# A change to a kernel

A Trainium2 kernel in Tile. Each change is traced through the code before it is run; then its result is given, and at the end why.

## The inputs

From the reference program:

~~~python
D_MODEL = 1024
BATCH = 1
SEQ = 512
DEPTH = 1
CHUNK = 64
HGRN_WIDTH = D_MODEL // 2
CONV_WIDTH = D_MODEL - HGRN_WIDTH
HGRN_EXPAND = 128
HGRN_HEADS = HGRN_WIDTH // HGRN_EXPAND
HGRN_HEAD_V = HGRN_WIDTH // HGRN_HEADS
CONV_KERNEL = 31
IN_COLS = 4 * HGRN_WIDTH + 2 * CONV_WIDTH
N_EXPERTS = 16
N_EXPERT_GROUPS = 4
EXPERTS_PER_GROUP = N_EXPERTS // N_EXPERT_GROUPS
TOP_K = 2
D_EXPERT = D_MODEL // 2
ALPHA = (2 * DEPTH) ** 0.25
BETA = (8 * DEPTH) ** -0.25
EPS = 1e-5
kernel_name = "hybrid_hgrn2_conformer_conv_grouped_moe_deepnorm"
_first_inputs = setup_inputs
_narrow_inputs = setup_inputs
~~~

The reference program's inputs, by name, type and shape:

~~~text
x: float32 [1, 512, 1024]
c: float32 [1, 1024]
ada_w: float32 [1, 1024, 6144]
ada_b: float32 [1, 6144]
w_in: float32 [1, 1024, 3072]
b_in: float32 [1, 3072]
hgrn_lb: float32 [1, 512]
hgrn_norm_w: float32 [1, 128]
conv_w: float32 [1, 31, 512]
conv_b: float32 [1, 512]
conv_ln_g: float32 [1, 512]
conv_ln_b: float32 [1, 512]
w_out: float32 [1, 1024, 1024]
b_out: float32 [1, 1024]
ln1_g: float32 [1, 1024]
ln1_b: float32 [1, 1024]
router_w: float32 [1024, 16]
router_bias: float32 [16]
w_gate: float32 [1, 16, 1024, 512]
w_up: float32 [1, 16, 1024, 512]
w_down: float32 [1, 16, 512, 1024]
ln2_g: float32 [1, 1024]
ln2_b: float32 [1, 1024]
~~~

## The kernel

This version passes the check below. Parts that the changes do not touch are left out, as marked.

~~~python
import math
from contextlib import ExitStack
from types import SimpleNamespace
import concourse.bass as bass
import concourse.tile as tile
from concourse import mybir
F32 = mybir.dt.float32
F32R = mybir.dt.float32r
F16 = mybir.dt.float16
BF16 = mybir.dt.bfloat16
I32 = mybir.dt.int32
AF = mybir.ActivationFunctionType
OP = mybir.AluOpType
AX = mybir.AxisListType
ET = mybir.EngineType
PSUM = bass.MemoryType.PSUM
T = 512
D = 1024
# ... lines 19 to 21 left out
EPS = 1e-5
def bcast_rows(ap, n, parts=128):
    return bass.AP(tensor=ap.tensor, offset=ap.offset, ap=[[0, parts], [1, n]])
def router(nc, tc, K, work, psum, lg_ps):
# ... lines 26 to 48 left out
    v.tensor_reduce(gm, gs, axis=AX.X, op=OP.max)
    eq = work.tile([128, 4, 4], F32, name="eq")
    v.tensor_tensor(eq, gs, gm[:, :, None].to_broadcast([128, 4, 4]), op=OP.is_equal)
    v.tensor_tensor(eq, eq, K.gcode[:, None, :].to_broadcast([128, 4, 4]), op=OP.mult)
    v.tensor_reduce(gm, eq, axis=AX.X, op=OP.max)
    v.tensor_tensor(eq, eq, gm[:, :, None].to_broadcast([128, 4, 4]), op=OP.is_equal)
    v.tensor_tensor(sel, sel, eq.rearrange("p t g -> p (t g)")[:, :, None].to_broadcast([128, 16, 4]), op=OP.mult)
# ... lines 56 to 58 left out
    pc = psum.tile([128, 2, 64], F32, name="pc")
# ... lines 60 to 62 left out
    v.tensor_tensor(code, sel3, K.eidx[:, None, :].to_broadcast([128, 4, 16]), op=OP.mult)
    hi = work.tile([128, 4], F32, name="hi")
    v.tensor_reduce(hi, code, axis=AX.X, op=OP.max)
    sel1 = work.tile([128, 4, 16], F32, name="sel1")
    v.tensor_tensor(sel1, code, hi[:, :, None].to_broadcast([128, 4, 16]), op=OP.is_equal)
# ... lines 68 to 70 left out
    v.tensor_reduce(ws[:, 0, :], wv, axis=AX.X, op=OP.add)
    v.tensor_tensor(wv, sel1, sg, op=OP.mult)
    v.tensor_reduce(ws[:, 1, :], wv, axis=AX.X, op=OP.add)
# ... lines 74 to 76 left out
    v.tensor_tensor(ws[:, 0, :], ws[:, 0, :], ws[:, 1, :], op=OP.subtract)
# ... lines 78 to 86 left out
    v.tensor_tensor(K.cnt, cnt, K.ebase, op=OP.subtract)
    pos = work.tile([128, 4, 16], F32, name="pos")
    v.tensor_tensor(pos, car, pc[:, 0, :].rearrange("p (t e) -> p t e", t=4), op=OP.add)
    slot = work.tile([128, 2, 4], F32, name="slot")
    ps_ = work.tile([128, 4, 16], F32, name="ps_")
    v.tensor_tensor(ps_, sel3, pos, op=OP.mult)
    v.tensor_reduce(slot[:, 0, :], ps_, axis=AX.X, op=OP.add)
    v.tensor_tensor(ps_, sel1, pos, op=OP.mult)
    v.tensor_reduce(slot[:, 1, :], ps_, axis=AX.X, op=OP.add)
    v.tensor_tensor(slot[:, 0, :], slot[:, 0, :], slot[:, 1, :], op=OP.subtract)
    v.tensor_copy(K.slot, slot)
    for n, iot, dst, nc_ in ((32, K.iota32, K.dst32, 256), (64, K.iota64, K.dst64, 128)):
# ... lines 99 to 101 left out
        col = work.tile([128, 2, 4], F32, name="col", bufs=2)
        v.tensor_scalar(loi, K.slot, n - 1, None, op0=OP.bitwise_and)
        v.tensor_copy(lo, loi)
        v.tensor_tensor(col, slot, lo, op=OP.subtract)
        pi = psum.tile([128, nc_], F32, name="pi")
        i = 0
        for k in range(2):
            for t in range(4):
                oh = work.tile([128, 128], F16, name="oh", bufs=3)
                v.tensor_scalar(oh, iot, lo[:, k, t:t + 1], None, op0=OP.is_equal)
                rh = work.tile([128, nc_], F16, name=f"rh{n}", bufs=3)
                v.tensor_scalar(rh, K.iotac[:, 0:256:n // 32], col[:, k, t:t + 1], K.tokc[:, k, t:t + 1],
                                op0=OP.is_equal, op1=OP.mult)
                nc.tensor.matmul(pi, oh, rh, start=i == 0, stop=i == 7)
# ... lines 116 to 119 left out
        if n == 32:
            v.scalar_tensor_tensor(dst, pi, K.qm4, pad, op0=OP.add, op1=OP.add)
            v.tensor_scalar(K.idx, dst, 2047, None, op0=OP.bitwise_and)
        else:
            half = work.tile([128, nc_], F32, name="half")
            v.tensor_scalar(half, pi, 0.5, K.hm2, op0=OP.mult, op1=OP.add)
            v.tensor_tensor(dst, half, pad, op=OP.add)
def ident_const(nc, K, C, W):
    v, g = nc.vector, nc.gpsimd
    io = W.tile([128, 128], I32, name="io")
    g.iota(io, pattern=[[1, 128]], base=0, channel_multiplier=-1)
    K.ident = C.tile([128, 128], F32, name="ident")
    v.tensor_scalar(K.ident, io, 0.0, None, op0=OP.is_equal)
    K.rexp = C.tile([128, 4], F32, name="rexp")
    v.memset(K.rexp, -0.5)
def moe_consts(nc, K, C, W):
    v, g = nc.vector, nc.gpsimd
    io = W.tile([128, 128], I32, name="io")
    g.iota(io, pattern=[[1, 128]], base=0, channel_multiplier=-1)
    K.tri = C.tile([128, 128], BF16, name="tri")
    v.tensor_scalar(K.tri, io, 0.0, None, op0=OP.is_gt)
    K.onesb = C.tile([128, 128], BF16, name="onesb")
    v.memset(K.onesb, 1.0)
    io2 = W.tile([128, 256], I32, name="io2")
    g.iota(io2, pattern=[[32, 256]], base=0, channel_multiplier=0)
    K.iota256 = C.tile([128, 256], F16, name="iota256")
    v.tensor_copy(K.iota256, io2)
    K.iotac = K.iota256
    io6 = W.tile([128, 2, 64], I32, name="io6")
    g.iota(io6, pattern=[[0, 2], [1, 64]], base=0, channel_multiplier=0)
    K.iota64 = C.tile([128, 128], F16, name="iota64")
    v.tensor_copy(K.iota64, io6.rearrange("p a b -> p (a b)"))
    io3 = W.tile([128, 4, 32], I32, name="io3")
    g.iota(io3, pattern=[[0, 4], [1, 32]], base=0, channel_multiplier=0)
    K.iota32 = C.tile([128, 128], F16, name="iota32")
    v.tensor_copy(K.iota32, io3.rearrange("p a b -> p (a b)"))
    io4 = W.tile([128, 2, 4], I32, name="io4")
    g.iota(io4, pattern=[[2048, 2], [512, 4]], base=4, channel_multiplier=4)
    K.tokc = C.tile([128, 2, 4], F32, name="tokc")
    v.tensor_copy(K.tokc, io4)
    io5 = W.tile([128, 1], I32, name="io5")
    g.iota(io5, pattern=[[0, 1]], base=0, channel_multiplier=1)
    K.qm4 = C.tile([128, 1], F32, name="qm4")
    K.hm2 = C.tile([128, 1], F32, name="hm2")
    K.pad32 = C.tile([128, 1], F32, name="pad32")
    K.pad64 = C.tile([128, 1], F32, name="pad64")
# ... lines 166 to 170 left out
    v.tensor_scalar(K.pad32, K.pad32, K.qm4, 4096.0, op0=OP.subtract, op1=OP.add)
    v.tensor_scalar(K.pad64, K.pad64, K.hm2, 2048.0, op0=OP.subtract, op1=OP.add)
    K.gcode = C.tile([128, 4], F32, name="gcode")
    K.rank0 = C.tile([128, 16, 4], F32, name="rank0")
    K.eidx = C.tile([128, 16], F32, name="eidx")
    K.ebase = C.tile([128, 16], F32, name="ebase")
# ... lines 177 to 182 left out
    K.rbias = C.tile([128, 16], F32, name="rbias")
    K.wk = C.tile([128, 2, 4], F32, name="wk")
    K.slot = C.tile([128, 2, 4], I32, name="slot_i")
    K.cnt = C.tile([128, 16], I32, name="cnt_i")
def moe_tables(K, C):
    K.idx = C.tile([128, 256], I32, name="idx_i")
    K.dst32 = C.tile([128, 256], I32, name="dst32")
    K.dst64 = C.tile([128, 128], I32, name="dst64")
    K.g2q = C.tile([128, 256], F32, name="g2q")
    K.g2h = C.tile([128, 512], F32, name="g2h")
def moe_loads(nc, K, wp, w_gate, w_up, w_down):
    def load(e):
        gu, dn = [], []
        for k in range(8):
# ... lines 197 to 199 left out
            gu.append(w)
        for f in range(4):
            w = wp.tile([128, 1024], F32, name="wt")
            nc.sync.dma_start(w, w_down[e, f * 128:(f + 1) * 128, :])
            dn.append(w)
        return gu, dn
    return load
def moe(nc, tc, K, work, psum, wload, wpre, u2d, ysd):
    v, g, s, pe = nc.vector, nc.gpsimd, nc.scalar, nc.tensor
    u2q = u2d.rearrange("t (q c) -> (t q) c", q=4)
    W = dict(wpre)
    XE = [work.tile([128, 256], F32, name=f"xe{i}", bufs=1) for i in range(4)]
    HB = [work.tile([128, 256], F32, name=f"hb{i}", bufs=1) for i in range(4)]
    def gather(e, b):
        xg = work.tile([128, 256], F32, name="xg", bufs=6) if b < 2 else XE[b % 4]
        c = e * 16 + b
        g.indirect_dma_start(out=xg, out_offset=None, in_=u2q,
                             in_offset=bass.IndirectOffsetOnAxis(ap=K.idx[:, c:c + 1], axis=0))
        return xg
    def gu(e, b, xgs, hb):
# ... lines 220 to 223 left out
        pt = psum.tile([128, 2, 4, m], F32, name="pt", bufs=2)
        for i, xg in enumerate(xgs):
            for c in range(2):
                pe.transpose(pt[:, c, :, 32 * i:32 * i + 32], xg[:, c * 128:(c + 1) * 128], K.ident)
        xT = work.tile([128, 2, 4, m], F32, name="xT", bufs=2)
        v.tensor_copy(xT, pt)
        pg = psum.tile([128, 2, cw], F32, name="pg", bufs=2)
# ... lines 231 to 236 left out
        sl = work.tile([128, cw], F32, name="sl", bufs=2)
        s.activation(sl, pg[:, 0, :], AF.Silu)
        h = HB[hb][:, :cw]
        v.tensor_tensor(h, pg[:, 1, :], sl, op=OP.mult)
        return e, b, n, hb
    def dn(e, b, n, hb):
# ... lines 243 to 246 left out
        ph = psum.tile([128, n, 128], F32, name="ph", bufs=2)
        for c in range(n):
            pe.transpose(ph[:, c, :], h[:, c * 128:(c + 1) * 128], K.ident)
        hT = work.tile([128, n, 128], F32, name="hT", bufs=2)
        v.tensor_copy(hT, ph)
        dw = 1024 // nt
        po = psum.tile([128, dw], F32, name="po", bufs=2)
        wd = W[e][1]
        for f in range(4):
            j, c = divmod(f, n)
            for q in range(nt):
                pe.matmul(po[m * q:m * q + m, :], hT[:, c, j * m:j * m + m], wd[f][:, dw * q:dw * q + dw],
                          start=f == 0, stop=f == 3)
        o = work.tile([128, dw], F32, name="o", bufs=2)
        v.tensor_tensor(o, po, K.g2q if n == 1 else K.g2h, op=OP.mult)
        dst, c = (K.dst32, e * 16 + b) if n == 1 else (K.dst64, e * 8 + b // 2)
        g.indirect_dma_start(out=ysd.rearrange("r (q c) -> (r q) c", c=dw),
                             out_offset=bass.IndirectOffsetOnAxis(ap=dst[:, c:c + 1], axis=0), in_=o, in_offset=None)
    engines = (ET.PE, ET.Activation, ET.DVE, ET.Pool)
    def extras(e, first, second):
        n_e = nc.values_load(K.cnt[0:1, e:e + 1], engines=engines, min_val=0, max_val=512)
        def level(b, prev, xgs):
            hb = next(i for i in (0, 1) if i != prev[3])
# ... lines 270 to 276 left out
            if nx is None:
# ... lines 278 to 299 left out
def layer_stats(nc, K, work, z, n, tag):
    v = nc.vector
    st = work.tile([128, n // 512, 6], F32, name=tag + "st", bufs=2)
    for i in range(n // 512):
        v.bn_stats(st[:, i, :], z[:, i * 512:(i + 1) * 512])
    mv = work.tile([128, 3], F32, name=tag + "mv", bufs=2)
    v.bn_aggr(mv[:, 0:2], st.rearrange("p a b -> p (a b)"))
    v.tensor_scalar(mv[:, 1:2], mv[:, 1:2], EPS, None, op0=OP.add)
    nc.gpsimd.tensor_tensor(mv[:, 2:3], mv[:, 1:2], K.rexp[:, 0:1], op=OP.pow)
    return mv[:, 0:1], mv[:, 2:3]
def tail(nc, tc, K, work, ysd, out):
    v, g = nc.vector, nc.gpsimd
    rows = []
    for k in range(2):
        for t in range(4):
            r = work.tile([128, 1024], F32, name=f"r{k}", bufs=2)
            nc.sync.dma_start(r, ysd[k * 512 + t * 128:k * 512 + (t + 1) * 128, :])
            rows.append(r)
    for t in range(4):
        z = K.x1a[:, t, :]
        v.scalar_tensor_tensor(z, rows[t], K.wk[:, 0, t:t + 1], z, op0=OP.mult, op1=OP.add)
    for t in range(4):
        z = K.x1a[:, t, :]
        v.scalar_tensor_tensor(z, rows[4 + t], K.wk[:, 1, t:t + 1], z, op0=OP.mult, op1=OP.add)
        mean, rstd = layer_stats(nc, K, work, z, 1024, "f")
        y = work.tile([128, 1024], F32, name="yo", bufs=2)
        v.scalar_tensor_tensor(y, z, mean, K.ln2g, op0=OP.subtract, op1=OP.mult)
        v.scalar_tensor_tensor(y, y, rstd, K.ln2b, op0=OP.mult, op1=OP.add)
        nc.sync.dma_start(out[t * 128:(t + 1) * 128, :], y)
NCH = 8
Q4 = 11
# ... lines 331 to 345 stand in the diff
    cw = W.tile([31, 512], F32, name="cw")
    nc.gpsimd.dma_start(cw, I["conv_w"][0])
# ... lines 348 to 358 stand in the diff
    v.tensor_copy(K.convw.rearrange("p m j -> p (m j)"), pw[:, :124])
    K.nbf = C.tile([128, 4], F32, name="nbf")
    v.tensor_scalar(K.nbf, K.cols[:, 4:8], -1.0, None, op0=OP.mult)
class Views:
    def __init__(self, alloc):
        self.alloc = alloc
    def tile(self, shape, dt, name):
        n = math.prod(shape[1:])
        t = self.alloc()[:shape[0], :n]
        if dt != F32:
            t = t.bitcast(dt)
        if len(shape) == 3:
            t = t.rearrange("p (a b) -> p a b", a=shape[1])
        return t
# ... lines 373 to 382 stand in the diff
        return A.tile([128, 512], F32, name="t2", bufs=T2)
    def q4():
        return A.tile([128, 1024], F32, name="q4", bufs=Q4)
# ... lines 386 to 391 stand in the diff
    CV = Views(lambda: A.tile([128, 512], F32, name="cv", bufs=4))
    crow = V.tile([8, 128], F32, "crow")
    s.dma_start(crow, I["c"].rearrange("o (r c) -> (o r) c", c=128))
    X = K.X
    U = A.tile([128, 16, 512], F32R, name="U")
    ab = I["ada_b"]
    x_t = I["x"].rearrange("(t p) d -> t p d", p=128)
    xns = []
    for t in range(4):
        xt = q4()
        nc.sync.dma_start(xt, x_t[t])
        xns.append(xt)
    def ada_load(part, i, ring):
        k, c0 = i // 2, part * 2048 + (i % 2) * 1024
        w = ring()
        nc.sync.dma_start(w, I["ada_w"][k * 128:(k + 1) * 128, c0:c0 + 1024])
        return w
    def ada_mul(pa, i, w):
        for jj in range(2):
            j = (i % 2) * 2 + jj
            pe.matmul(pa[32 * j:32 * j + 32, :], condr[:, i // 2, :], w[:, jj * 512:(jj + 1) * 512],
                      start=i < 2, stop=i >= 14)
    def ada_bias(part, b_):
        g.dma_start(b_, bass.AP(tensor=ab.tensor, offset=ab.offset + part * 2048, ap=[[512, 4], [0, 32], [1, 512]]))
        return b_
    early = [ada_load(0, i, q4 if i < 7 else w4) for i in range(11)]
    ident_const(nc, K, K.C, V)
    pc = ms()
    pe.transpose(pc[:, :8], crow, K.ident[:8, :8])
    cond = A.tile([128, 8], F32, name="cond")
    s.activation(cond, pc[:, :8], AF.Sigmoid)
    v.tensor_tensor(cond, cond, pc[:, :8], op=OP.mult)
    condr = A.tile([128, 8, 32], F32, name="condr")
    v.tensor_copy(condr, cond[:, :, None].to_broadcast([128, 8, 32]))
    rows, cw = load_smalls(nc, K, CV, I)
    bias1 = ada_bias(0, A.tile([128, 512], F32, name="cv", bufs=4))
    pa = ms()
    for i in range(4):
        ada_mul(pa, i, early[i])
    st = [layer_stats(nc, K, A, xns[0], 1024, "x")]
    for t in range(4):
        if t < 3:
            st.append(layer_stats(nc, K, A, xns[t + 1], 1024, "x"))
        mean, rstd = st[t]
        v.tensor_scalar(xns[t], xns[t], mean, rstd, op0=OP.subtract, op1=OP.mult)
    for k in range(8):
        p = pj()
        for t in range(4):
            pe.transpose(p[:, t * 128:(t + 1) * 128], xns[t][:, k * 128:(k + 1) * 128], K.ident)
        s.activation(X[:, k, :], p, AF.Copy)
        if k < 7:
            ada_mul(pa, 4 + k, early[4 + k])
    for i in range(11, 16):
        early.append(ada_load(0, i, q4 if i < 15 else w4))
    turn_smalls(nc, K, K.C, psum, rows, cw)
    moe_consts(nc, K, K.C, V)
    mix_consts(nc, K, K.C, V)
    for i in range(11, 16):
        ada_mul(pa, i, early[i])
    mrow = t2()
    v.tensor_tensor(mrow, pa, bias1, op=OP.add)
    pm = ms()
    for c in range(4):
        pe.transpose(pm[:, c * 128:(c + 1) * 128], mrow[:, c * 128:(c + 1) * 128], K.ident)
    mcol = A.tile([128, 4, 4], F32, name="mcol")
    v.tensor_copy(mcol, pm.rearrange("p (c j r) -> p c j r", c=4, j=4)[:, :, :, 0])
    v.tensor_scalar(mcol[:, :, 2:4], mcol[:, :, 2:4], 1.0, None, op0=OP.add)
    def modulated(k):
        sh, sc = mcol[:, k % 4, k // 4:k // 4 + 1], mcol[:, k % 4, 2 + k // 4:3 + k // 4]
        s.activation(U[:, k, :], X[:, k, :], AF.Identity, bias=sh, scale=sc)
        v.tensor_scalar(X[:, k, :], X[:, k, :], sc, sh, op0=OP.mult, op1=OP.add)
        v.tensor_tensor(U[:, 8 + k, :], X[:, k, :], U[:, k, :].bitcast(F32), op=OP.subtract)
    w_in, w_out = I["w_in"], I["w_out"]
    srcs = [w_in[st * 256:(st + 1) * 256, gi * 512:(gi + 1) * 512] for gi in (4, 5, 1, 0, 2, 3) for st in range(4)]
    srcs += [w_out[st * 256:(st + 1) * 256, n * 512:(n + 1) * 512] for n in range(2) for st in range(4)]
    raws, parts = {}, {}
    ahead = [26]
    def fetch(i):
        if i < ahead[0] and i not in raws:
            raws[i] = w4().rearrange("p (k n) -> p k n", k=2)
            nc.sync.dma_start(raws[i], srcs[i].rearrange("(k p) n -> p k n", p=128))
    def split(i, eng=None):
        if i < len(srcs) and i not in parts:
            fetch(i)
            if i == 31:
                H, L = (A.tile([128, 1024], F32, name="w4", bufs=W4).bitcast(F32R).rearrange("p (k n) -> p k n", k=2)
                        for _ in range(2))
            else:
                H = A.tile([128, 2, 512], F32R, name="wH", bufs=WB)
                L = A.tile([128, 2, 512], F32R, name="wL", bufs=WB)
            s.activation(H, raws[i], AF.Copy)
            (eng or g).tensor_tensor(L, raws[i], H.bitcast(F32), op=OP.subtract)
            parts[i] = H, L
    def step(i, out, channel_major):
# ... lines 486 to 495 stand in the diff
                    prods = ((U[:, k, sl], H[:, kk, :]), (U[:, k, sl], L[:, kk, :]), (U[:, 8 + k, sl], H[:, kk, :]))
# ... lines 497 to 513 stand in the diff
    split(0)
    modulated(0)
    modulated(1)
    split(1)
    for k in range(2, 8):
        modulated(k)
    ap_ = A.tile([128, 4, 542], F32, name="apad")
    g.memset(ap_[:, :, 0:30], 0.0)
    ca = []
    for m, p in enumerate(project(0, True)):
        t_ = A.tile([128, 512], F32, name="cv", bufs=4)
        s.activation(t_, p, AF.Identity, bias=col(K, "b_in", 16 + m))
        ca.append(t_)
    for m, p in enumerate(project(1, True)):
        sgm = t2()
# ... lines 529 to 535 stand in the diff
    part = [A.tile([128, 512], F32, name="cpart", bufs=4) for _ in range(4)]
    nd = 31 - NACT
    def conv_act(m, j):
        def f():
            pr = part[m] if j == nd else t2()
# ... lines 541 to 546 stand in the diff
            w = K.convw[:, m, j:j + 1]
            if j == 0:
                v.tensor_scalar(acc[m], ap_[:, m, 0:512], w, col(K, "conv_b", m), op0=OP.mult, op1=OP.add)
# ... lines 550 to 579 stand in the diff
        v.scalar_tensor_tensor(q_[h], pq[h], col(K, "b_in", h), sgm, op0=OP.add, op1=OP.mult)
    dec = A.tile([128, 4, NCH], F32, name="dec")
    ext = A.tile([128, 4, 2, NCH], F32, name="ext")
    def decays(h):
        b = bs[h]
        bf = b.rearrange("p c i -> p (c i)")
        nc.sync.dma_start(spill[0, h], bf)
        nc.sync.dma_start(spill[1, h], q_[h])
        nc.sync.dma_start(spill[2, h], kk_[h])
# ... lines 589 to 626 stand in the diff
                          for x in (p, q_[h], SC[h], K.cmask4))
        for t in range(4):
            sl = slice(t * 128, (t + 1) * 128)
            pe.matmul(p5[:, t, :, 1, :], kk_[h][:, sl], q5[:, t, :, 1, :], start=True, stop=True)
            for c in range(2):
                r = t * 128 + c * 64
                pe.matmul(p[64 * c:64 * c + 32, r:r + 32], kk_[h][:, r:r + 32], q_[h][:, r:r + 32], start=True, stop=True)
        for c in range(2):
            v.copy_predicated(m5[:, :, c, 1, :], c5[:, :, c, 1, :], p5[:, :, c, 1, :])
# ... lines 636 to 687 stand in the diff
                      skip_group_check=True)
            for i in range(2):
                c = 2 * t + i
# ... lines 691 to 706 stand in the diff
                                   so[t][:, h * 128:(h + 1) * 128], op0=OP.mult, op1=OP.mult)
        return ha
    def turn(h, ha):
# ... lines 710 to 777 stand in the diff
        ga, be = col(K, "conv_ln_g", m), col(K, "conv_ln_b", m)
# ... lines 779 to 785 stand in the diff
    nc.sync.dma_start(xz, I["x"].rearrange("(t p) d -> p t d", p=128))
    bc = {}
    for nm, src in (("bo", I["b_out"]), ("g1", modd[0:2, :]), ("sh2", modd[2:4, :]), ("sc2", modd[4:6, :]),
# ... lines 789 to 842 stand in the diff
        sl = slice(t * 128, (t + 1) * 128)
        for k in range(8):
            H, L = parts[28 + k // 2]
# ... lines 846 to 851 stand in the diff
            norm2(t - 1)
        if t >= 2:
            logits(t - 2)
    norm2(3)
    logits(2)
    logits(3)
def general(nc, tc, K, A, ms, bad, spill, SC, t2):
    v, g, s, pe = nc.vector, nc.gpsimd, nc.scalar, nc.tensor
    flag = nc.values_load(bad[0:1, 0:1], engines=(ET.PE, ET.Activation, ET.DVE, ET.Pool), min_val=0, max_val=1)
    with tc.If(flag > 0):
        for h in range(4):
            v.memset(SC[h], 0.0)
        for h in range(4):
            bqk = []
            for i in range(3):
                t_ = t2()
                g.dma_start(t_, spill[i, h])
                bqk.append(t_)
            b, q, k = bqk
            for lv in range(7):
                x_ = t2()
                if lv:
# ... lines 874 to 876 left out
                    mid = bv[:, :, 0, n - 1:n].to_broadcast([128, nb, n])
                    v.tensor_tensor(xv[:, :, 1, :], bv[:, :, 1, :], mid, op=OP.subtract)
                    v.tensor_tensor(xv[:, :, 0, :], mid, bv[:, :, 0, :], op=OP.subtract)
                    s.activation(x_, x_, AF.Exp)
                    v.tensor_tensor(xv[:, :, 1, :], xv[:, :, 1, :], qv[:, :, 1, :], op=OP.mult)
                    v.tensor_tensor(xv[:, :, 0, :], xv[:, :, 0, :], kv[:, :, 0, :], op=OP.mult)
                    left = right = x_
                else:
                    left, right = k, q
                p = ms()
                for t in range(4):
                    sl = slice(t * 128, (t + 1) * 128)
                    pe.matmul(p[:, sl], left[:, sl], right[:, sl], start=True, stop=True)
                v.copy_predicated(SC[h].rearrange("p (t j) -> p t j", t=4), K.lmask[:, lv, None, :].to_broadcast([128, 4, 128]),
                                  p.rearrange("p (t j) -> p t j", t=4))
# ... lines 892 to 898 stand in the diff
    v.memset(K.smask.rearrange("p (c i) -> p c i", i=64)[:, :, 0:1], 0.0)
    st = W.tile([128, 3, 128], I32, name="st")
    g.iota(st[:, 0, :], pattern=[[0, 128]], base=0, channel_multiplier=1)
    g.iota(st[:, 1, :], pattern=[[1, 128]], base=0, channel_multiplier=0)
    v.tensor_tensor(st[:, 2, :], st[:, 0, :], st[:, 1, :], op=OP.bitwise_xor)
    lt = W.tile([128, 128], F32, name="lt")
    v.tensor_tensor(lt, st[:, 0, :], st[:, 1, :], op=OP.is_lt)
    K.lmask = C.tile([128, 7, 128], mybir.dt.uint8, name="lmask")
    K.cmask = W.tile([128, 128], F32, name="cmask")
    sh = W.tile([128, 128], I32, name="sh")
    v.tensor_scalar(K.lmask[:, 0, :], st[:, 2, :], 0.0, None, op0=OP.is_equal)
    v.tensor_copy(K.cmask, K.lmask[:, 0, :])
    for lv in range(1, 7):
        v.tensor_scalar(sh, st[:, 2, :], lv - 1, None, op0=OP.logical_shift_right)
        v.scalar_tensor_tensor(K.lmask[:, lv, :], sh, 1.0, lt, op0=OP.is_equal, op1=OP.mult)
        v.tensor_tensor(K.cmask, K.cmask, K.lmask[:, lv, :], op=OP.max)
    K.cmask4 = C.tile([128, 512], mybir.dt.uint8, name="cmask4")
    v.tensor_copy(K.cmask4.rearrange("p (t j) -> p t j", t=4), K.cmask[:, None, :].to_broadcast([128, 4, 128]))
def hybrid(tc, ctx, I, out):
    nc = tc.nc
    K = SimpleNamespace()
    modd = nc.dram_tensor("modd", (8, 512), F32, kind="Internal").ap()
    spill = nc.dram_tensor("spill", (3, 4, 128, 512), F32, kind="Internal").ap()
    u2d = nc.dram_tensor("u2d", (T, D), F32, kind="Internal").ap()
    ysd = nc.dram_tensor("ysd", (2 * T + 64, D), F32, kind="Internal").ap()
    C = ctx.enter_context(tc.tile_pool(name="C", bufs=1))
    K.C = C
    K.X = C.tile([128, 8, 512], F32, name="X")
    with tc.tile_pool(name="ps", bufs=1, space=PSUM) as ps:
        with tc.tile_pool(name="A", bufs=1) as A, tc.manual_schedule():
            mixer(nc, tc, K, I, ps, A, modd, spill, u2d)
    K.x1a = K.X.rearrange("p (t a) n -> p t (a n)", t=4)
    with tc.tile_pool(name="tb", bufs=1) as tb, tc.tile_pool(name="wp", bufs=36) as wp:
        moe_tables(K, tb)
        nc.gpsimd.dma_start(K.g2q, bass.AP(tensor=modd.tensor, offset=modd.offset + 6 * 512, ap=[[256, 4], [0, 32], [1, 256]]))
        nc.gpsimd.dma_start(K.g2h, bass.AP(tensor=modd.tensor, offset=modd.offset + 6 * 512, ap=[[512, 2], [0, 64], [1, 512]]))
        load = moe_loads(nc, K, wp, I["w_gate"][0], I["w_up"][0], I["w_down"][0])
        pre = {0: load(0), 1: load(1)}
        with tc.tile_pool(name="rp", bufs=1, space=PSUM) as rp, tc.tile_pool(name="rw", bufs=1) as rw:
            router(nc, tc, K, rw, rp, [K.lg[:, t, :] for t in range(4)])
        with tc.tile_pool(name="mp", bufs=1, space=PSUM) as mp, tc.tile_pool(name="mw", bufs=1) as mw:
            moe(nc, tc, K, mw, mp, load, pre, u2d, ysd)
    with tc.tile_pool(name="tw", bufs=1) as tw:
        K.ln2g = tw.tile([128, D], F32, name="ln2g")
        K.ln2b = tw.tile([128, D], F32, name="ln2b")
        nc.scalar.dma_start(K.ln2g, bcast_rows(I["ln2_g"], D))
        nc.scalar.dma_start(K.ln2b, bcast_rows(I["ln2_b"], D))
        tail(nc, tc, K, tw, ysd, out)
_INS = ["x", "c", "ada_w", "ada_b", "w_in", "b_in", "hgrn_norm_w", "conv_w", "conv_b", "conv_ln_g", "conv_ln_b",
        "w_out", "b_out", "ln1_g", "ln1_b", "router_w", "router_bias", "w_gate", "w_up", "w_down", "ln2_g", "ln2_b"]
def kernel(**inputs):
    import numpy as _np
    import concourse.bacc as _bacc
    from concourse.bass_utils import run_bass_kernel_spmd as _run
    nc = _bacc.Bacc("TRN2", target_bir_lowering=False, num_devices=1)
    arrays, I = {}, {}
    for name in _INS:
        a = _np.ascontiguousarray(inputs[name])
        arrays[f"in_{name}_dram"] = a
        I[name] = nc.dram_tensor(f"in_{name}_dram", a.shape, mybir.dt.from_np(a.dtype), kind="ExternalInput").ap()
    for name in ("x", "ada_w", "w_in", "w_out"):
        I[name] = I[name][0]
    out = nc.dram_tensor("out_0_dram", (1, T, D), F32, kind="ExternalOutput").ap()
    with tile.TileContext(nc) as tc:
        with ExitStack() as ctx:
            hybrid(tc, ctx, I, out[0])
    r = _run(nc, [arrays], core_ids=[0])
    return r.results[0]["out_0_dram"]
~~~

## The check

Each version is built for the chip and then run in the instruction-level simulator with its race detector on. The run must end, and the outputs must be finite and agree with the reference within bounds. A version can fail by a data race, a semaphore race, a deadlock, NaN or inf, wrong values, a read of memory that it has not written, or a refusal by the build. The simulator fills memory that was never written with NaN and refuses most reads of bytes that still belong to an earlier tile. Tile gives a tile its slot at its first write; tiles of one tag take their slots in the order in which the code first writes them, while other ready work may be reordered; a deadlock over slots is found when the kernel is built.

## Change 1, to the kernel above

~~~diff
--- before.py
+++ after.py
@@ -331,15 +331,14 @@
 T2 = 8
 W4 = 4
 WB = 3
-NACT = 8
-SB = 4
+NACT = 9
 LIM = 80.0
 def load_smalls(nc, K, W, I):
     rows = W.tile([128, 128], F32, name="rows")
     nc.vector.memset(rows, 0.0)
     r = 0
     K.c0 = {}
-    for nm, n in (("b_in", 24), ("conv_b", 4), ("conv_ln_g", 4), ("conv_ln_b", 4)):
+    for nm, n in (("b_in", 24), ("conv_b", 4), ("conv_ln_g", 4), ("conv_ln_b", 4), ("hgrn_norm_w", 1)):
         nc.gpsimd.dma_start(rows[r:r + n, :], I[nm].rearrange("o (r c) -> (o r) c", c=128))
         K.c0[nm] = r
         r += n
@@ -348,11 +347,11 @@
     return rows, cw
 def turn_smalls(nc, K, C, psum, rows, cw):
     v = nc.vector
-    pt = psum.tile([128, 512], F32, name="ms", bufs=4)
+    pt = psum.tile([128, 512], F32, name="ms", bufs=3)
     nc.tensor.transpose(pt[:, :128], rows, K.ident)
     K.cols = C.tile([128, 64], F32, name="cols")
     v.tensor_copy(K.cols, pt[:, :64])
-    pw = psum.tile([128, 512], F32, name="ms", bufs=4)
+    pw = psum.tile([128, 512], F32, name="ms", bufs=3)
     for m in range(4):
         nc.tensor.transpose(pw[:, m * 31:(m + 1) * 31], cw[:, m * 128:(m + 1) * 128], K.ident[:31, :31])
     K.convw = C.tile([128, 4, 31], F32, name="convw")
@@ -373,10 +372,23 @@
 def col(K, nm, i):
     c = K.c0[nm] + i
     return K.cols[:, c:c + 1]
+class Load:
+    def __init__(self, eng, base, per):
+        self.eng, self.base, self.per, self.at = eng, base, per, 0.0
+    def __getattr__(self, name):
+        f = getattr(self.eng, name)
+        def call(out, *a, **k):
+            n = math.prod(out.shape[1:])
+            self.at += 1.0 if "dma" in name else self.base + self.per * n
+            return f(out, *a, **k)
+        return call
 def mixer(nc, tc, K, I, psum, A, modd, spill, u2d):
-    v, g, s, pe = nc.vector, nc.gpsimd, nc.scalar, nc.tensor
+    v, g, s = Load(nc.vector, 0.1, 0.001), Load(nc.gpsimd, 0.1, 0.0022), Load(nc.scalar, 0.2, 0.0008)
+    pe = Load(nc.tensor, 0.0, 0.00042)
     def ms():
-        return psum.tile([128, 512], F32, name="ms", bufs=4)
+        return psum.tile([128, 512], F32, name="ms", bufs=3)
+    def pa_():
+        return psum.tile([128, 512], F32, name="pa", bufs=1)
     def pj():
         return psum.tile([128, 512], F32, name="pj", bufs=4)
     def t2():
@@ -386,6 +398,8 @@
     def q4pair():
         a = [q4() for _ in range(2)]
         return [a[i // 2][:, (i % 2) * 512:(i % 2 + 1) * 512] for i in range(4)]
+    def bb():
+        return A.tile([128, 512], F32, name="bb", bufs=4)
     def w4():
         return A.tile([128, 1024], F32, name="w4", bufs=W4)
     V = Views(t2)
@@ -486,10 +500,10 @@
         split(i + 2)
         fetch(i + 4)
         H, L = parts[i]
-        for kk in range(2):
-            k = (i % 4) * 2 + kk
-            for m in range(4):
-                sl = slice(m * 128, (m + 1) * 128)
+        for m in range(4):
+            sl = slice(m * 128, (m + 1) * 128)
+            for kk in range(2):
+                k = (i % 4) * 2 + kk
                 if channel_major:
                     prods = ((H[:, kk, sl], U[:, k, :]), (H[:, kk, sl], U[:, 8 + k, :]), (L[:, kk, sl], U[:, k, :]))
                 else:
@@ -497,17 +511,20 @@
                 for j, (x, y) in enumerate(prods):
                     pe.matmul(out[m], x, y, start=k == 0 and j == 0, stop=k == 7 and j == 2)
     dve, act = [], []
-    def fill(nd, na):
-        for q, n in ((dve, nd), (act, na)):
-            for _ in range(min(n, len(q))):
-                q.pop(0)()
-    def project(gi, channel_major, between=None, nd=0, na=0):
+    def fill(all_=False):
+        for e in (v, s, g):
+            e.at = max(e.at, pe.at - 8.0)
+        while dve and (all_ or v.at < pe.at):
+            dve.pop(0)()
+        while act and (all_ or (s.at < pe.at and g.at < pe.at)):
+            act.pop(0)()
+    def project(gi, channel_major, between=None):
         out = [pj() for _ in range(4)]
         for st in range(4):
             step(gi * 4 + st, out, channel_major)
             if between:
                 between(st)
-            fill(nd, na)
+            fill()
         return out
     for i in range(4):
         fetch(i)
@@ -529,7 +546,6 @@
         s.activation(sgm, p, AF.Sigmoid, bias=col(K, "b_in", 20 + m))
         v.tensor_tensor(ap_[:, m, 30:542], ca[m], sgm, op=OP.mult)
     b = I["b_in"]
-    g.dma_start(K.nw, bcast_rows(I["hgrn_norm_w"], 128))
     g.dma_start(K.bvo, bass.AP(tensor=b.tensor, offset=b.offset + 1024, ap=[[0, 128], [512, 2], [1, 512]]))
     g.dma_start(K.rbias, bcast_rows(I["router_bias"], 16))
     acc = [A.tile([128, 512], F32, name="cv", bufs=4) for _ in range(4)]
@@ -541,6 +557,7 @@
             s.activation(pr, ap_[:, m, j:j + 512], AF.Copy, scale=K.convw[:, m, j:j + 1])
             if j > nd:
                 g.tensor_tensor(part[m], part[m], pr, op=OP.add)
+        f.m = m
         return f
     def conv_dve(m, j):
         def f():
@@ -550,30 +567,39 @@
             else:
                 v.scalar_tensor_tensor(acc[m], ap_[:, m, j:j + 512], w, acc[m], op0=OP.mult, op1=OP.add)
         return f
+    def conv_sum(m):
+        def f():
+            while act and act[0].m <= m:
+                act.pop(0)()
+            v.tensor_tensor(acc[m], acc[m], part[m], op=OP.add)
+        return f
     for m in range(4):
-        dve += [conv_dve(m, j) for j in range(nd)]
+        dve += [conv_dve(m, j) for j in range(nd)] + [conv_sum(m)]
         act += [conv_act(m, j) for j in range(nd, 31)]
     kk_ = q4pair()
     q_ = q4pair()
     bs = []
-    pf = project(2, True, nd=6, na=2)
+    pf = project(2, True)
+    fa = []
     for h in range(4):
         s.activation(kk_[h], pf[h], AF.Sigmoid, bias=K.nbf[:, h:h + 1], scale=-1.0)
-    fa = []
-    for h in range(4):
         a_ = t2()
         s.activation(a_, pf[h], AF.Abs, bias=col(K, "b_in", 4 + h))
-        f_ = A.tile([128, NCH, 64], F32, name="bb", bufs=4).rearrange("p c i -> p (c i)")
+        f_ = bb()
         v.tensor_scalar(f_, pf[h], col(K, "b_in", 4 + h), 0.0, op0=OP.add, op1=OP.min)
         fa.append((a_, f_))
     def logs(h):
-        a_, f_ = fa[h]
-        s.activation(a_, a_, AF.Exp, scale=-1.0)
-        s.activation(a_, a_, AF.Ln, bias=1.0)
-        v.tensor_tensor(a_, f_, a_, op=OP.subtract)
-        v.tensor_tensor_scan(f_, K.smask, a_, 0.0, op0=OP.mult, op1=OP.add)
-        bs.append(f_.rearrange("p (c i) -> p c i", c=NCH))
-    pq = project(3, True, between=logs, nd=5, na=2)
+        if h:
+            return
+        for a_, f_ in fa:
+            s.activation(a_, a_, AF.Exp, scale=-1.0)
+        for a_, f_ in fa:
+            s.activation(a_, a_, AF.Ln, bias=1.0)
+        for a_, f_ in fa:
+            v.tensor_tensor(a_, f_, a_, op=OP.subtract)
+            v.tensor_tensor_scan(f_, K.smask, a_, 0.0, op0=OP.mult, op1=OP.add)
+            bs.append(f_.rearrange("p (c i) -> p c i", c=NCH))
+    pq = project(3, True, between=logs)
     for h in range(4):
         sgm = t2()
         s.activation(sgm, pq[h], AF.Sigmoid, bias=col(K, "b_in", h))
@@ -589,38 +615,63 @@
         df = t2()
         d = df.rearrange("p (c i) -> p c i", c=NCH)
         v.tensor_tensor(d, b, b[:, :, 31:32].to_broadcast([128, NCH, 64]), op=OP.subtract)
+        e2f = t2()
+        v.tensor_tensor(e2f.rearrange("p (c i) -> p c i", c=NCH), b[:, :, 63:64].to_broadcast([128, NCH, 64]), b,
+                        op=OP.subtract)
         v.tensor_copy(ext[:, h, 0, :], d[:, :, 0])
         v.tensor_scalar(ext[:, h, 1, :], d[:, :, 63], -1.0, None, op0=OP.mult)
-        ef = t2()
-        s.activation(ef, bf, AF.Exp)
         e3 = t2()
         s.activation(e3, df, AF.Exp)
         s.activation(df, df, AF.Exp, scale=-1.0)
-        e2f = t2()
-        v.tensor_tensor(e2f.rearrange("p (c i) -> p c i", c=NCH), b[:, :, 63:64].to_broadcast([128, NCH, 64]), b,
-                        op=OP.subtract)
         s.activation(e2f, e2f, AF.Exp)
+        ef = t2()
+        s.activation(ef, bf, AF.Exp)
         g.tensor_tensor(X[:, h, :], q_[h], ef, op=OP.mult)
+        g.tensor_tensor(X[:, 4 + h, :], kk_[h], e2f, op=OP.mult)
         v.tensor_copy(dec[:, h, :], ef.rearrange("p (c i) -> p c i", c=NCH)[:, :, 63])
-        g.tensor_tensor(X[:, 4 + h, :], kk_[h], e2f, op=OP.mult)
         v.tensor_tensor(q_[h], q_[h], e3, op=OP.mult)
         v.tensor_tensor(kk_[h], kk_[h], df, op=OP.mult)
+    def ada_rest(i):
+        pa = pa_()
+        w = [ada_load(i + 1, j, w4) for j in range(3)]
+        b_ = ada_bias(i + 1, bb())
+        for j in range(16):
+            if j + 3 < 16:
+                w.append(ada_load(i + 1, j + 3, w4))
+            ada_mul(pa, j, w[j])
+            yield
+        mr = bb()
+        v.tensor_tensor(mr, pa, b_, op=OP.add)
+        if i == 1:
+            v.tensor_scalar(mr[0:64], mr[0:64], 1.0, None, op0=OP.add)
+        for j in range(4):
+            g.dma_start(modd[i * 4 + j:i * 4 + j + 1, :], mr[32 * j:32 * j + 1, :])
+        rows2.append(mr)
+        yield
+    rows2 = []
+    def ada_chain():
+        for i in range(2):
+            yield from ada_rest(i)
+    adas = ada_chain()
+    def more_ada(n):
+        for _ in range(n):
+            next(adas, None)
     vt = q4pair()
-    pv = project(4, False, between=decays, nd=4, na=2)
+    pv = project(4, False, between=decays)
     for t, p in enumerate(pv):
         v.tensor_tensor(vt[t], p, K.bvo[:, 0, :], op=OP.add)
     exm = A.tile([128, 1], F32, name="exm")
-    v.tensor_reduce(exm, ext.rearrange("p a b c -> p (a b c)"), axis=AX.X, op=OP.max)
     exr = A.tile([1, 1], F32, name="exr")
     bad = A.tile([1, 1], I32, name="bad")
     def check():
+        v.tensor_reduce(exm, ext.rearrange("p a b c -> p (a b c)"), axis=AX.X, op=OP.max)
         px = ms()
         pe.transpose(px[0:1, 0:128], exm, K.ident)
         v.tensor_reduce(exr, px[0:1, 0:128], axis=AX.X, op=OP.max)
         v.tensor_scalar(bad, exr, LIM, None, op0=OP.is_gt)
     SC = q4pair()
     for h in range(4):
-        v.memset(SC[h], 0.0)
+        g.memset(SC[h], 0.0)
     def scores(h):
         p = ms()
         p5, q5, m5, c5 = (x.rearrange("p (t c u i) -> p t c u i", c=2, u=2, i=32)
@@ -636,52 +687,48 @@
             rows = slice(64 * c, 64 * c + 32)
             v.copy_predicated(m5[rows, :, c, 0, :], c5[rows, :, c, 0, :], p5[rows, :, c, 0, :])
     SS = {}
-    def states(h):
+    def heads(h):
         pk = ms()
         for t in range(4):
             sl = slice(t * 128, (t + 1) * 128)
             pe.transpose(pk[:, sl], X[:, 4 + h, sl], K.ident)
         kT = t2()
         s.activation(kT, pk, AF.Copy)
-        return kT
-    def states2(h, kT):
-        S = A.tile([128, 7, 128], F32, name="S", bufs=SB)
-        pu = None
+        scores(h)
+        if h == 0:
+            check()
+        S = A.tile([128, 7, 128], F32, name="S", bufs=4)
+        pu = [ms(), ms()]
+        us = []
         for c in range(7):
-            if c % 4 == 0:
-                pu = ms()
             t, r = c // 2, (c % 2) * 64
-            u_ = pu[:, (c % 4) * 128:(c % 4 + 1) * 128]
-            pe.matmul(u_, kT[r:r + 64, t * 128:(t + 1) * 128], vt[t][r:r + 64, h * 128:(h + 1) * 128],
+            us.append(pu[c % 2][:, (c // 2) * 128:(c // 2 + 1) * 128])
+            pe.matmul(us[c], kT[r:r + 64, t * 128:(t + 1) * 128], vt[t][r:r + 64, h * 128:(h + 1) * 128],
                       start=True, stop=True)
-            if c == 0:
-                v.tensor_copy(S[:, 0, :], u_)
-            else:
-                v.scalar_tensor_tensor(S[:, c, :], S[:, c - 1, :], dec[:, h, c:c + 1], u_, op0=OP.mult, op1=OP.add)
+        v.tensor_copy(S[:, 0, :], us[0])
+        for c in range(1, 7):
+            v.scalar_tensor_tensor(S[:, c, :], S[:, c - 1, :], dec[:, h, c:c + 1], us[c], op0=OP.mult, op1=OP.add)
         SS[h] = S
-    kTs = {}
-    def heads(st):
-        kTs[st] = states(st)
-        scores(st)
-        if st == 0:
-            check()
-        states2(st, kTs[st])
-    po = project(5, False, between=heads, nd=1, na=2)
+    po = project(5, False, between=heads)
     so = q4pair()
     for t, p in enumerate(po):
         v.tensor_tensor(so[t], p, K.bvo[:, 1, :], op=OP.add)
         sgm = t2()
         s.activation(sgm, so[t], AF.Sigmoid)
         g.tensor_tensor(so[t], so[t], sgm, op=OP.mult)
-        g.tensor_tensor(so[t].rearrange("p (h j) -> p h j", h=4), so[t].rearrange("p (h j) -> p h j", h=4),
-                        K.nw[:, None, :].to_broadcast([128, 4, 128]), op=OP.mult)
+    more_ada(4)
+    fill()
     general(nc, tc, K, A, ms, bad, spill, SC, t2)
-    def put_h(i, p):
-        s.activation(U[:, i, :], p, AF.Copy)
-        v.tensor_tensor(U[:, 8 + i, :], p, U[:, i, :].bitcast(F32), op=OP.subtract)
+    def put_h(i, p, gain=None):
+        if gain is None:
+            s.activation(U[:, i, :], p, AF.Copy)
+            v.tensor_tensor(U[:, 8 + i, :], p, U[:, i, :].bitcast(F32), op=OP.subtract)
+        else:
+            s.activation(U[:, i, :], p, AF.Copy, scale=gain)
+            v.scalar_tensor_tensor(U[:, 8 + i, :], p, gain, U[:, i, :].bitcast(F32), op0=OP.mult, op1=OP.subtract)
     def outputs(h):
         S = SS[h]
-        p = ms()
+        p = pj()
         for t in range(4):
             sl = slice(t * 128, (t + 1) * 128)
             pe.matmul(p[:, sl], SC[h][:, sl], vt[t][:, h * 128:(h + 1) * 128], start=True, stop=False,
@@ -691,16 +738,15 @@
                 if c:
                     pe.matmul(p[64 * i:64 * i + 64, sl], X[:, h, c * 64:(c + 1) * 64], S[:, c - 1, :],
                               start=False, stop=i == 1, skip_group_check=True)
-        return p
-    def rms(h, p):
         sq = t2()
         s.activation(sq, p, AF.Square)
-        r_ = A.tile([128, 2, 4], F32, name="rr", bufs=2)
+        r_ = A.tile([128, 2, 4], F32, name="rr", bufs=3)
         v.tensor_reduce(r_[:, 0, :], sq.rearrange("p (t j) -> p t j", t=4), axis=AX.X, op=OP.add)
         v.tensor_scalar(r_[:, 0, :], r_[:, 0, :], 1.0 / 128, EPS, op0=OP.mult, op1=OP.add)
         g.tensor_tensor(r_[:, 1, :], r_[:, 0, :], K.rexp, op=OP.pow)
-        return r_
-    def gated(h, p, r_):
+        return p, r_
+    def gated(h):
+        p, r_ = ph[h]
         ha = t2().rearrange("p (t j) -> p t j", t=4)
         for t in range(4):
             v.scalar_tensor_tensor(ha[:, t, :], p[:, t * 128:(t + 1) * 128], r_[:, 1, t:t + 1],
@@ -710,68 +756,43 @@
         pt = ms()
         for t in range(4):
             pe.transpose(pt[:, t * 128:(t + 1) * 128], ha[:, t, :], K.ident)
-        return pt
-    def ada_rest(i):
-        pa = pj()
-        w = [ada_load(i + 1, j, w4) for j in range(3)]
-        b_ = ada_bias(i + 1, t2())
-        for j in range(16):
-            if j + 3 < 16:
-                w.append(ada_load(i + 1, j + 3, w4))
-            ada_mul(pa, j, w[j])
-            yield
-        mr = t2()
-        v.tensor_tensor(mr, pa, b_, op=OP.add)
-        for j in range(4):
-            g.dma_start(modd[i * 4 + j:i * 4 + j + 1, :], mr[32 * j:32 * j + 1, :])
-        yield
-    def ada_chain():
-        for i in range(2):
-            yield from ada_rest(i)
-    adas = ada_chain()
-    def more_ada(n):
-        for _ in range(n):
-            next(adas, None)
-    ph, rh, hh = {}, {}, {}
-    for h in range(4):
-        ph[h] = outputs(h)
-        rh[h] = rms(h, ph[h])
-        fill(6, 3)
-        more_ada(3)
-        if h:
-            hh[h - 1] = gated(h - 1, ph[h - 1], rh[h - 1])
-            pt = turn(h - 1, hh[h - 1])
-            more_ada(2)
-            put_h(h - 1, pt)
-    hh[3] = gated(3, ph[3], rh[3])
-    more_ada(4)
-    put_h(3, turn(3, hh[3]))
-    fill(200, 200)
-    for m in range(4):
-        v.tensor_tensor(acc[m], acc[m], part[m], op=OP.add)
+        put_h(h, pt, col(K, "hgrn_norm_w", 0))
+    ph = {}
+    ph[0] = outputs(0)
+    more_ada(3)
+    ph[1] = outputs(1)
+    ha = gated(0)
+    more_ada(3)
+    for h in range(1, 4):
+        turn(h - 1, ha)
+        if h < 3:
+            ph[h + 1] = outputs(h + 1)
+        ha = gated(h)
+        fill()
+        more_ada(4)
+    turn(3, ha)
+    fill(True)
     more_ada(100)
     cn = []
     cmv = A.tile([128, 4, 8], F32, name="cmv")
+    ahead[0] = len(srcs)
+    fetch(26)
+    fetch(27)
     for t in range(4):
-        p = ms()
+        p = ms() if t else pa_()
         for m in range(4):
             pe.transpose(p[:, m * 128:(m + 1) * 128], acc[m][:, t * 128:(t + 1) * 128], K.ident)
         mv = cmv[:, t, :]
-        st = mv[:, 2:8]
-        v.bn_stats(st, p)
-        v.bn_aggr(mv[:, 0:2], st)
-        v.tensor_scalar(mv[:, 1:2], mv[:, 1:2], EPS, None, op0=OP.add)
-        g.tensor_tensor(mv[:, 2:3], mv[:, 1:2], K.rexp[:, 0:1], op=OP.pow)
-        cn.append((p, mv))
+        v.bn_stats(mv[:, 2:8], p)
+        v.bn_aggr(mv[:, 0:2], mv[:, 2:8])
+        cn.append(p)
+    v.tensor_scalar(cmv[:, :, 1], cmv[:, :, 1], EPS, None, op0=OP.add)
+    g.tensor_tensor(cmv[:, :, 2], cmv[:, :, 1], K.rexp, op=OP.pow)
     for t in range(4):
-        p, mv = cn[t]
         c_ = t2()
-        v.tensor_scalar(c_, p, mv[:, 0:1], mv[:, 2:3], op0=OP.subtract, op1=OP.mult)
+        v.tensor_scalar(c_, cn[t], cmv[:, t, 0:1], cmv[:, t, 2:3], op0=OP.subtract, op1=OP.mult)
         cn[t] = c_
-    ahead[0] = len(srcs)
-    fetch(26)
-    fetch(27)
-    for m in range(4):
+    def conv_out(m):
         p = ms()
         for t in range(4):
             pe.transpose(p[:, t * 128:(t + 1) * 128], cn[t][:, m * 128:(m + 1) * 128], K.ident)
@@ -779,7 +800,7 @@
         sgm = t2()
         s.activation(sgm, p, AF.Sigmoid, bias=be, scale=ga)
         l_ = t2()
-        v.tensor_scalar(l_, p, ga, be, op0=OP.mult, op1=OP.add)
+        s.activation(l_, p, AF.Identity, bias=be, scale=ga)
         v.tensor_tensor(l_, l_, sgm, op=OP.mult)
         put_h(4 + m, l_)
     xz = X.rearrange("p (t a) n -> p t (a n)", t=4)
@@ -789,54 +810,89 @@
                     ("l1g", I["ln1_g"]), ("l1b", I["ln1_b"])):
         bc[nm] = q4()
         g.dma_start(bc[nm], bcast_rows(src, 1024))
+    late = A.tile([128, 7, 128], F32, name="S", bufs=4)
+    rw, rws = (late[:, i, :].rearrange("p (k e) -> p k e", k=8) for i in range(2))
+    g.dma_start(rw, I["router_w"].rearrange("(k p) e -> p k e", p=128))
+    out = [pj() for _ in range(4)]
+    step(24, out, False)
+    conv_out(0)
+    conv_out(1)
+    step(25, out, False)
+    conv_out(2)
+    conv_out(3)
+    step(26, out, False)
     g.tensor_tensor(bc["bo"], bc["bo"], bc["g1"], op=OP.mult)
-    g.tensor_scalar(bc["sc2"], bc["sc2"], 1.0, 0.0, op0=OP.add, op1=OP.add)
     for t in range(4):
         v.scalar_tensor_tensor(xz[:, t, :], xz[:, t, :], ALPHA, bc["bo"], op0=OP.mult, op1=OP.add)
+    pm = ms()
+    mod2 = late[:, 2, 0:32].rearrange("p (i c j) -> p i c j", i=2, c=4)
+    for i in range(2):
+        for c in range(4):
+            pe.transpose(pm[:, c * 128:(c + 1) * 128], rows2[i][:, c * 128:(c + 1) * 128], K.ident)
+        v.tensor_copy(mod2[:, i], pm.rearrange("p (c j r) -> p c j r", c=4, j=4)[:, :, :, 0])
+        pm = ms()
+    shr = t2()
+    for k in range(8):
+        v.tensor_scalar(rws[:, k, :], rw[:, k, :], mod2[:, 1, k % 4, k // 4:k // 4 + 1], None, op0=OP.mult)
+    step(27, out, False)
+    for hf in range(2):
+        v.tensor_copy(shr.rearrange("p (c r) -> p c r", c=4), mod2[:, 0, :, 2 + hf:3 + hf].to_broadcast([128, 4, 128]))
+        for c in range(4):
+            k = hf * 4 + c
+            pe.matmul(pm[:, :16], shr[:, c * 128:(c + 1) * 128], rw[:, k, :], start=k == 0, stop=k == 7)
+    lg0 = A.tile([128, 16], F32, name="lg0")
+    v.tensor_copy(lg0, pm[:, :16])
+    zst = A.tile([128, 4, 2, 6], F32, name="zst4")
     def residual(t, n, p, eng):
         ns = slice(n * 512, (n + 1) * 512)
         y = t2()
         v.tensor_tensor(y, p, bc["g1"][:, ns], op=OP.mult)
         eng.tensor_tensor(xz[:, t, ns], xz[:, t, ns], y, op=OP.add)
-    rw = A.tile([128, 8, 16], F32, name="rw")
-    g.dma_start(rw, I["router_w"].rearrange("(k p) e -> p k e", p=128))
-    p0 = project(6, False)
     for t in range(4):
-        residual(t, 0, p0[t], g)
+        residual(t, 0, out[t], g)
     split(30)
     split(31)
+    def stats(t):
+        mv = A.tile([128, 3], F32, name="zmv", bufs=4)
+        v.bn_aggr(mv[:, 0:2], zst[:, t].rearrange("p a b -> p (a b)"))
+        v.tensor_scalar(mv[:, 1:2], mv[:, 1:2], EPS, None, op0=OP.add)
+        g.tensor_tensor(mv[:, 2:3], mv[:, 1:2], K.rexp[:, 0:1], op=OP.pow)
+        return mv[:, 0:1], mv[:, 2:3]
     zt = {}
     def norm1(t):
         z = xz[:, t, :]
-        mean, rstd = layer_stats(nc, K, A, z, 1024, "z")
-        norm(t, z, z, mean, rstd, bc["l1g"], bc["l1b"])
-    def norm(t, dst, src, mean, rstd, gain, shift):
-        v.scalar_tensor_tensor(dst, src, mean, gain, op0=OP.subtract, op1=OP.mult)
+        v.bn_stats(zst[:, t, 1, :], z[:, 512:1024])
+        mean, rstd = stats(t)
+        v.scalar_tensor_tensor(z, z, mean, bc["l1g"], op0=OP.subtract, op1=OP.mult)
         if t >= 2:
-            v.scalar_tensor_tensor(dst, dst, rstd, shift, op0=OP.mult, op1=OP.add)
+            v.scalar_tensor_tensor(z, z, rstd, bc["l1b"], op0=OP.mult, op1=OP.add)
         else:
-            s.activation(dst, dst, AF.Copy, scale=rstd)
-            g.tensor_tensor(dst, dst, shift, op=OP.add)
+            s.activation(z, z, AF.Copy, scale=rstd)
+            g.tensor_tensor(z, z, bc["l1b"], op=OP.add)
     def norm2(t):
         z = xz[:, t, :]
-        mean, rstd = layer_stats(nc, K, A, z, 1024, "z")
-        u2 = q4()
-        norm(t, u2, z, mean, rstd, bc["sc2"], bc["sh2"])
-        nc.sync.dma_start(u2d[t * 128:(t + 1) * 128, :], u2)
-        zt[t] = u2
+        for i in range(2):
+            v.bn_stats(zst[:, t, i, :], z[:, i * 512:(i + 1) * 512])
+        mean, rstd = stats(t)
+        n2 = q4()
+        v.tensor_scalar(n2, z, mean, rstd, op0=OP.subtract, op1=OP.mult)
+        zt[t] = n2
     def logits(t):
-        u2 = zt[t]
+        n2 = zt[t]
         uT = q4().rearrange("p (k j) -> p k j", k=8)
         for hf in range(2):
             p = ms()
             for k in range(4):
                 kk = hf * 4 + k
-                pe.transpose(p[:, k * 128:(k + 1) * 128], u2[:, kk * 128:(kk + 1) * 128], K.ident)
+                pe.transpose(p[:, k * 128:(k + 1) * 128], n2[:, kk * 128:(kk + 1) * 128], K.ident)
             s.activation(uT[:, hf * 4:hf * 4 + 4, :], p.rearrange("p (k j) -> p k j", k=4), AF.Copy)
         pl = ms()
         for k in range(8):
-            pe.matmul(pl[:, :16], uT[:, k, :], rw[:, k, :], start=k == 0, stop=k == 7)
-        v.tensor_copy(K.lg[:, t, :], pl[:, :16])
+            pe.matmul(pl[:, :16], uT[:, k, :], rws[:, k, :], start=k == 0, stop=k == 7)
+        v.tensor_tensor(K.lg[:, t, :], pl[:, :16], lg0, op=OP.add)
+        g.tensor_tensor(n2, n2, bc["sc2"], op=OP.mult)
+        g.tensor_tensor(n2, n2, bc["sh2"], op=OP.add)
+        nc.sync.dma_start(u2d[t * 128:(t + 1) * 128, :], n2)
         s.activation(xz[:, t, :], xz[:, t, :], AF.Copy, scale=ALPHA)
     for t in range(4):
         p = pj()
@@ -846,6 +902,9 @@
             for j, (x, y) in enumerate(((U[:, k, sl], H[:, k % 2, :]), (U[:, k, sl], L[:, k % 2, :]),
                                         (U[:, 8 + k, sl], H[:, k % 2, :]))):
                 pe.matmul(p, x, y, start=k == 0 and j == 0, stop=k == 7 and j == 2)
+        if t == 0:
+            for i in range(4):
+                v.bn_stats(zst[:, i, 0, :], xz[:, i, 0:512])
         residual(t, 1, p, v)
         norm1(t)
         if t >= 1:
@@ -892,7 +951,6 @@
 def mix_consts(nc, K, C, W):
     v, g = nc.vector, nc.gpsimd
     K.bvo = C.tile([128, 2, 512], F32, name="bvo")
-    K.nw = C.tile([128, 128], F32, name="nw")
     K.lg = C.tile([128, 4, 16], F32, name="lg")
     K.smask = C.tile([128, 512], BF16, name="smask")
     v.memset(K.smask, 1.0)
~~~

### Trace

1. The hunks, in order.
- Constants: `NACT` 8→9 (so `nd` = 22), `SB` removed; `hgrn_norm_w` becomes row 36 of `rows`.
- `turn_smalls` and `ms()`: PSUM tag `ms` goes from 4 to 3 slots. New PSUM tag `pa` (1 slot), new helper `bb()` on tag `bb` (4 slots). `Load` wraps the engines as a cost counter.
- `step`: loop order m outer, kk inner. `fill` becomes driven by the counters.
- `K.nw` and its DMA are removed; `conv_sum` joins the `dve` queue.
- `pf`: ScalarE Sigmoid, Abs and VectorE min merged into one loop; `logs` does all heads at st = 0.
- `decays` reordered (tag `t2`). `ada_rest` moves up and uses `pa_()`, `bb()`, `w4`; it keeps `mr` in `rows2`.
- `heads`: 7 matmuls into `pu[0]`, `pu[1]`; `check` takes the reduce; memset of `SC` goes to GpSimd.
- `outputs` uses `pj()`; `put_h` takes a gain.
- Conv norm: `cn[0]` in `pa_()`; `conv_out` interleaved with `step(24..27)`.
- New `late` (tag `S`), `rws`, `mod2`, `shr`, `lg0`, `zst`; the logits use the folded router weights.

2. PSUM total: `ms` 3 + `pa` 1 + `pj` 4 = 8 banks of [128, 512] fp32. That is exactly the 8 available.

3. `Load`: every printed call passes its output first, so `out.shape` exists. `general` takes raw engines from `nc`. Closed.

4. `step`: for each `out[m]`, k runs 2·(i%4), 2·(i%4)+1, j 0..2. `start` falls on k = 0, j = 0 and `stop` on k = 7, j = 2. Each `out[m]` is its own bank, so no group clears another's bits.

5. Do three `ms` slots suffice early on? `pc` takes one, `pa = ms()` lives until `mrow`. `pc` is released after `cond`. `turn_smalls` uses `pt`, then `pw`: peak `pa` + 2 = 3. `pm` follows `pa`'s last read.

6. `heads(0)`: `pk`, `p` (scores), `px`, `pu[0]`, `pu[1]` is five tiles over three slots. `pk` is released after the `kT` copy; `p` after its `copy_predicated` reads; `px` after the reduce into `exr`. All these reads are written before the first `pu` write, so no cycle. Even c use rows 0–63 and go to `pu[0]` at columns 0, 128, 256, 384; odd c use rows 64–127 and go to `pu[1]` at 0, 128, 256. The Trainium skill, "PSUM — Partial Sum Buffer", warns that different row tiles writing one bank collide; this split gives each row tile its own bank. `ext` is fully written by `decays(0..3)` in `project(4)` before `check`.

7. Tag `bb`: four `f_` tiles fill it until `decays(h)` reads them last. `ada_rest(0)` starts at `more_ada(4)`, after `project(5)`: `b_`(0), `mr`(0), `b_`(1), `mr`(1) make four. Both `mr` stay in `rows2`; the count fits exactly.

8. Tag `w4` (4 slots) at `more_ada(4)`: `ahead` is 26, so `raws[24]`, `raws[25]` were fetched at steps 20, 21 and split at steps 22, 23. The ring is free; ada holds at most `w[j..j+3]` = 4. Before `general`, `w[4..6]` stay live, and `general` uses no `w4`. `pa` stays open across the `If` in its own bank, which `general`'s `ms` tiles do not touch. `fetch(26)`, `fetch(27)` come after `more_ada(100)`.

9. Tag `t2` (8 slots) in `logs`: four `a_` live, plus `pr` tiles from `fill`, each released by its GpSimd add. In `decays`: `df`, `e2f`, `e3`, `ef` = 4. In the output phase: `ha` plus `sq`, then `pr`. In `conv_out`: `cn[0..3]`, `sgm`, `l_` = 6, then 8 for the second call. If slots rotate, `conv_out(0)` takes the 5th and 6th, `conv_out(1)` the 7th and 8th, and `conv_out(2)`'s `sgm` is 9th while `cn[0]` is still needed by `conv_out(3)`. With allocation from the free pool it takes the released `sgm` slot; Tile allocates from a free pool, so 6 live fits.

10. Do `step(24..27)` read `U` in time? Step 24 needs k = 0, 1 and step 25 needs k = 2, 3, written by `turn(0..3)`. Step 26 needs k = 4, 5 and step 27 k = 6, 7; `conv_out(0..3)` all precede step 26. `wH`/`wL` have 3 slots: `split(26)` at step 24 follows `parts[23]`'s release, with 24, 25 live. `split(30)` follows step 27 with 28, 29 live; part 31 uses two `w4` slots beside `raws[31]`, and `raws[30]` is released by `split(30)`: 3 or 4 live. Fits.

11. `pj` in the output phase: `po` is consumed by `so`. At most `ph[h]`, `ph[h+1]` are live. `rr` has 3 slots for 2 live. `out` takes four after `gated(3)`. `cn` holds `pa` plus three `ms`, all released by the `c_` loop before `conv_out(0)`. `pa` was last read into `mr`(1).

12. `conv_sum(m)`: it drains `act` entries with `m` ≤ its own, so `part[m]` is complete before the add. It also runs after the 22 `conv_dve`. Taps 0..21 and 22..30 cover 31.

13. Gain: `pt` holds head channel j on partition j, and `cols[:, 36]` holds `hgrn_norm_w[j]` on partition j; 36 < 64. The high part is `Copy` with scale, the low part is p·gain − high. This equals the removed multiply of `so` by `K.nw`.

14. `late` is the 5th `S` tile; `SS[0..3]` are released after `outputs(3)`. `rw`, `rws` are columns of slices 0 and 1, `mod2` the first 32 of slice 2; each is written before it is read.

15. Folding. `modd` rows 0–1 are g1, 2–3 sh2, 4–5 sc2. `mr`(0) partitions 32j hold chunk j, so `mod2[p,0,c,j]` is element j·512 + c·128 + p. sh2 for k = 4·hf + c is j = 2 + hf, as `shr` reads. sc2 is `mr`(1) j = 0, 1, partitions 0–63, where `+1.0` is added before both the `modd` DMA and the transposes; g2 on 64–127 is untouched, and the removed `bc["sc2"]` add is thereby replaced. `rws` uses j = k//4, c = k%4. `lg0[m,e]` = Σ sh2·rw for every m. Logits = n2·rws + lg0, correct. The third `pm` is used for `lg0` in one group, k 0..7. `shr` is rewritten at hf = 1 after four reads; Tile tracks that.

16. `zst[:, i, 0, :]` is taken at t = 0 after all `residual(t, 0, …)`; half 0 is final then. `norm2(t-1)` overwrites only `zst[:, t-1]`, after `norm1(t-1)` used it. In `logits`, GpSimd scales `n2` in SBUF after its transposes. Strided `cmv[:, :, 1]` is [128, 4], matching `rexp`.

17. ScalarE and VectorE reading one bank (`pf[h]`, `put_h`) are serialized by Tile's bank tracker. In `conv_out` both readers of `p` are now ScalarE. SBUF growth: `lg0` 64 B, `zst4` 192 B, `zmv`, `rr`; `nw` and `rw` (512 B each) are gone. The manual-schedule behaviour with `more_ada` straddling the `If` is not decided by printed lines.

18. No fault follows from the printed lines. The riskiest new accesses are the folded router path and the exact slot counts. `tensor_scalar(mr[0:64], mr[0:64], 1.0, …)` before the DMA closes the first; `pu[c % 2]` closes the row-tile hazard. A slot deadlock remains the likeliest residual risk. The forecast is a pass.

Verdict before the run: it passes the check (chance of passing: 66 in 100).

### Result

The version passed the check.

## Why change 1 passed

A near version deadlocked:

~~~text
DeadlockException: Deadlock detected!
Tile w4_2137 (needed by I-2138, InstDMACopy from kernel.py::419) is waiting for a slot of tag 'w4' (without tag= or offset=, a tile's tag is its name) of pool 'A' (bufs=4); all of that tag's slots are held by w4_1745, w4_1749, w4_1753, w4_2133.
Tile t2_1775 (needed by I-1770, BassTileConditionalBlock from kernel.py::918) is waiting for a slot of tag 't2' (without tag= or offset=, a tile's tag is its name) of pool 'A' (bufs=8); only 1 of that tag's slots is held (by t2_1739), but this control-flow block can't start until as many are free as its body uses.
[cut]
~~~

From that version to this one:

~~~diff
--- before.py
+++ after.py
@@ -399,4 +399,6 @@
         a = [q4() for _ in range(2)]
         return [a[i // 2][:, (i % 2) * 512:(i % 2 + 1) * 512] for i in range(4)]
+    def bb():
+        return A.tile([128, 512], F32, name="bb", bufs=4)
     def w4():
         return A.tile([128, 1024], F32, name="w4", bufs=W4)
@@ -584,5 +586,5 @@
         a_ = t2()
         s.activation(a_, pf[h], AF.Abs, bias=col(K, "b_in", 4 + h))
-        f_ = A.tile([128, NCH, 64], F32, name="bb", bufs=4).rearrange("p c i -> p (c i)")
+        f_ = bb()
         v.tensor_scalar(f_, pf[h], col(K, "b_in", 4 + h), 0.0, op0=OP.add, op1=OP.min)
         fa.append((a_, f_))
@@ -633,5 +635,5 @@
         pa = pa_()
         w = [ada_load(i + 1, j, w4) for j in range(3)]
-        b_ = ada_bias(i + 1, t2())
+        b_ = ada_bias(i + 1, bb())
         for j in range(16):
             if j + 3 < 16:
@@ -639,5 +641,5 @@
             ada_mul(pa, j, w[j])
             yield
-        mr = t2()
+        mr = bb()
         v.tensor_tensor(mr, pa, b_, op=OP.add)
         if i == 1:
@@ -701,5 +703,5 @@
         for c in range(7):
             t, r = c // 2, (c % 2) * 64
-            us.append(pu[c // 4][:, (c % 4) * 128:(c % 4 + 1) * 128])
+            us.append(pu[c % 2][:, (c // 2) * 128:(c // 2 + 1) * 128])
             pe.matmul(us[c], kT[r:r + 64, t * 128:(t + 1) * 128], vt[t][r:r + 64, h * 128:(h + 1) * 128],
                       start=True, stop=True)
~~~

The weak point is `more_ada(4)` placed before `general`. It opens `ada_rest(0)`, whose bias tile `b_` is read only by `v.tensor_tensor(mr, pa, b_, op=OP.add)`, after 16 `ada_mul` calls. Twelve of those calls come after the `If`.

The deciding rule comes from the message: a control-flow block cannot start until as many slots of a tag are free as its body uses. `general` calls `t2()` 4 × (3 + 7) = 40 times, of which 36 tiles are written (no printed line writes `x_` at `lv` 0), and the message shows that one held slot of 8 blocks it.

In the near version `b_` came from `t2()`, likely t2_1739, so the block waited on `b_`. `b_` waited on the remaining matmuls, likely queued behind the block. The `w4` line is the same cycle: likely `w[4..6]` are w4_1745, w4_1749 and w4_1753, `w[7]` is w4_2133, and `w[8]` is w4_2137, which needs a slot that only those matmuls free.

`b_ = ada_bias(i + 1, bb())` moves the bias to tag `bb`. No printed line of `general` uses that tag, and its four `f_` tiles are finished after `decays`. The original kernel also used `t2()` here, but called `more_ada` only after `general`.

On a chip. No chip run of this version is shown, and a pass in the simulator leaves that open.

The trace in hindsight. Step 7 touched the deciding line but only counted four `bb` tiles against four slots. It did not ask why `b_` must stay out of `t2`. Step 8 checked `w4` and `pa` across the `If`; step 9 counted `t2` in four phases but not at `general`, which allocates from it. Step 17 left `more_ada` straddling the `If` open. The pass settles that doubt for this version, and the near version shows it was a real risk. Step 18 was right to call a slot deadlock the likeliest residual risk, though it did not tie it to `t2` and the `If`. Step 9 rested on free-pool slot choice, which the build accepted.

To carry over. When work is moved so that it starts before a `tc.If` block and finishes after it, list every tile live across the block and check that they leave free as many slots of each tag as the block's body still needs.
